# A change to a kernel

A Trainium2 kernel in raw Bass. Each change is traced through the code before it is run; then its result is given, and at the end why.

## The inputs

From the reference program:

~~~python
D_MODEL = 1024
BATCH = 1
SEQ = 512
DEPTH = 2
CHUNK = 64
MEM_LEN = 256
N_A_LAYERS = DEPTH // 2
N_B_LAYERS = DEPTH - N_A_LAYERS
MEM_HEADS = 4
MEM_HEAD_DIM = 64
MEM_W = MEM_HEADS * MEM_HEAD_DIM
MAIN_W = D_MODEL - MEM_W
CONV_W = MAIN_W
CONV_K = 3
DIFF_HEAD_DIM = 64
DIFF_HEADS = MAIN_W // (2 * DIFF_HEAD_DIM)
DIFF_QK = DIFF_HEADS * DIFF_HEAD_DIM
ROPE_DIM = DIFF_HEAD_DIM // 4
ROPE_THETA = 500000.0
D_FF = 4 * D_MODEL
Q_BLOCK = 128
EPS = 1e-6
SUBLN_EPS = 1e-5
DEPTH_2 = 1
D_MIX = D_MODEL
CONV_CH = D_MIX // 2
CONV_GROUPS = 8
CONV_WIDTH = 31
SB_HEADS = 8
SB_HEAD_DIM = 64
SB_WIDTH = SB_HEADS * SB_HEAD_DIM
D_FF_2 = int(math.ceil((8 * D_MODEL / 3) / 256) * 256)
IN_COLS = 2 * CONV_CH + 3 * SB_WIDTH
_drawn_inputs = setup_inputs
def setup_inputs(seed=0):
    out = dict(first_inputs(seed))
    for name, value in second_inputs(seed + 1).items():
        if name != "x":
            out[name + "_2"] = value
    return out
def setup_inputs(seed=0):
    import zlib
    import numpy as np
    out = dict(_drawn_inputs(seed))
    spreads = {}
    factors = {'norm_mlp': 3.811,
     'b_q_norm': 8.0,
     'b_subln': 45.368,
     'kv_norm': 5.144,
     'k_norm': 8.0,
     'mem_norm': 8.0,
     'mem_q_norm': 8.0,
     'mem_k_norm': 8.0,
     'conv_b_2': 22.424,
     'conv_ln_g_2': 117.511,
     'conv_ln_b_2': 200.0,
     'g_pre_mix_2': 8.0,
     'attn_norm_g_2': 64.0,
     'g_post_mix_2': 31.494,
     'g_pre_ffn_2': 24.734,
     'g_post_ffn_2': 34.996}
    for name, (base, spread) in spreads.items():
        noise = np.random.default_rng([zlib.crc32(name.encode()), seed]).standard_normal(out[name].shape)
        drawn = base * np.exp(spread * noise) if base else spread * noise
        out[name] = __import__('jax').numpy.asarray(drawn.astype(out[name].dtype))
    for name, factor in factors.items():
        out[name] = (out[name] * factor).astype(out[name].dtype)
    return out
~~~

## The kernel

This version passes the check below. Parts that the changes do not touch are left out, as marked.

~~~python
import math
import numpy as np
import concourse.bass as bass
from concourse import mybir
ALU = mybir.AluOpType
ACT = mybir.ActivationFunctionType
AX = mybir.AxisListType
F32 = mybir.dt.float32
F32R = mybir.dt.float32r
BF16 = mybir.dt.bfloat16
S = 512
D = 1024
EPS = 1e-6
SUBLN_EPS = 1e-5
LAM_INIT = 0.8 - 0.6 * math.exp(-0.3)
N_RAW = 4
N_SPLIT = 3
BASE = 16512
NEG = -1e30
COLS = {}
def pack(inp):
    parts, at = [], 0
    def put(name, v):
        nonlocal at
        v = np.asarray(v).reshape(-1, 128)
        COLS[name] = at
        at += v.shape[0]
        parts.append(v)
# ... lines 29 to 60 left out
    def __init__(self, eng):
        self.eng, self.used, self.sem, self.val = eng, False, None, None
def named(waits):
    if waits is None:
        return []
    if isinstance(waits, Tok):
        return [waits]
    return [t for w in waits for t in named(w)]
class Place:
    def __init__(self):
        self.busy, self.readers = False, []
    def own(self):
        assert not self.busy
        self.busy = True
        return self.readers
    def give(self, *readers):
        assert self.busy
        self.busy, self.readers = False, list(readers)
def run(steps):
    for _ in steps:
        pass
def weave(units, main=None, per=1, newest_first=False):
    units, flying = list(units), []
    while units or flying or main is not None:
        if units:
            flying.append(units.pop(0))
        for u in (flying[::-1] if newest_first else list(flying)):
            if next(u, "end") == "end":
                flying.remove(u)
        for _ in range(per):
            if main is not None and next(main, "end") == "end":
                main = None
class Prog:
    def __init__(self):
        self.q = {e: [] for e in ("tensor", "vector", "scalar", "gpsimd", "sync")}
    def op(self, eng, fn, *wait):
        t = Tok(eng)
        flat = named(wait)
        for w in flat:
            w.used = True
        self.q[eng].append((fn, flat, t))
        return t
    def pe(self, fn, *w):
        return self.op("tensor", fn, *w)
    def dve(self, fn, *w):
        return self.op("vector", fn, *w)
    def act(self, fn, *w):
        return self.op("scalar", fn, *w)
    def pool(self, fn, *w):
        return self.op("gpsimd", fn, *w)
    def dma(self, eng, out, in_, sem, *w):
        t = self.op(eng, lambda e: e.dma_start(out, in_), *w)
        sem[1] += 16
        t.sem, t.val, t.used = sem[0], sem[1], True
        return t
    def emit(self, nc, sems, block):
# ... lines 117 to 122 left out
        def program(eng):
            def run(e):
                seen = {}
                for fn, waits, t in self.q[eng]:
# ... lines 127 to 136 left out
                    if i is not None and t.sem is not None:
                        i.then_inc(t.sem, 16 if t.sem is not sems[eng] else 1)
            return run
        block.tensor(program("tensor"))
# ... lines 141 to 144 left out
def build(nc, cols, ins, out):
    P = Prog()
    pe, dve, act, pool = P.pe, P.dve, P.act, P.pool
    sem_n = [0]
    def sem():
        sem_n[0] += 1
        return [nc.alloc_semaphore(f"d{sem_n[0]}"), 0]
    top = [BASE]
    names = [0]
    def place(shape, dt, offset):
        names[0] += 1
        return nc.alloc_sbuf_tensor_at(f"sb{names[0]}", shape, dt, offset=offset)
    def size(shape, dt):
        n = int(np.prod(shape[1:])) * (2 if dt == BF16 else 4)
        return (n + 31) // 32 * 32
    def sb(shape, dt=F32):
        t = place(shape, dt, top[0])
        top[0] += size(shape, dt)
        assert top[0] <= 229344, top[0]
        return t
    banks = [nc.alloc_psum_tensor(f"ps{b}", [128, 512], F32) for b in range(8)]
    bank = [Place() for _ in range(8)]
    X = sb([128, 4, D])
    Ah, Al = sb([128, 8, S], F32R), sb([128, 8, S], F32R)
    a_off, b_off = top[0] - 32768, top[0]
    Bh, Bl = sb([128, 8, S], F32R), sb([128, 8, S], F32R)
    RAW = [sb([128, 1024]) for _ in range(N_RAW)]
    WH = [sb([128, 1024], F32R) for _ in range(N_SPLIT)]
    WL = [sb([128, 1024], F32R) for _ in range(N_SPLIT)]
    CON = sb([128, 2 * 128 + 64])
    COL = sb([128, ins["pack"].shape[1]])
    NTRI, NONE_ = sb([128, 128], F32R), sb([128, 128], F32R)
    IDB, CHB = sb([128, 128], BF16), sb([128, 128], BF16)
    STB = sb([128, 256], BF16)
    HALF = sb([128, 2])
    RB = sb([128, S])
    RS = sb([128, 64])
    HST = sb([128, 64])
    SM = sb([128, 4, 48])
    r_off = top[0]
    r_size = 229344 - r_off
    IDENT = CON[:, 0:128]
    ONES = CON[:, 128:256]
    def col(name, j=0, n=1):
        return COL[:, cols[name] + j:cols[name] + j + n]
    def region(off=None):
        at = [r_off if off is None else off]
        def take(shape, dt=F32):
            t = place(shape, dt, at[0])
            at[0] += size(shape, dt)
            assert at[0] <= 229344, at[0]
            return t
        take.at = at
        return take
    SQ = place([128, D], F32, 229344 - 4096)
    r_end = 229344 - 4096
    sq = Place()
# ... lines 202 to 216 left out
    def slab(w, r0, kt, c0, nc_):
        slabs.append((w[r0:r0 + kt * 128, c0:c0 + nc_].rearrange("(k p) c -> p k c", p=128), kt, nc_))
    def full(w, c0, n, rows=8):
        for c in range(c0, c0 + n, 512):
            for k in range(0, rows, 2):
                slab(w, k * 128, 2, c, 512)
    W = ins
# ... lines 224 to 247 left out
    FG = (8, 8, 6)
# ... lines 249 to 255 left out
    NSLAB = len(slabs)
# ... lines 257 to 261 left out
    def load_next():
        i = state["load"]
        if i >= NSLAB:
            return
        src, kt, n = slabs[i]
        w = split_of[i - N_RAW] if i >= N_RAW else []
        dst = RAW[i % N_RAW][:, 0:kt * n].rearrange("p (k c) -> p k c", k=kt)
        loaded[i] = P.dma("sync", dst, src, raw_sem[i % N_RAW], w)
        state["load"] += 1
# ... lines 271 to 274 left out
        _, kt, n = slabs[i]
# ... lines 276 to 285 left out
    def use_slab():
        i = state["use"]
        while state["split"] <= i:
            split_part()
        state["use"] += 1
        return i, WH[i % N_SPLIT], WL[i % N_SPLIT], split_of[i]
    def mm3(ps, lh, ll, rh, rl, start, stop, waits=(), skip=False):
        k = dict(skip_group_check=True) if skip else {}
        pe(lambda e: e.matmul(ps, lh, rh, start=start, stop=False, **k), *waits)
        pe(lambda e: e.matmul(ps, lh, rl, start=False, stop=False, **k))
        return pe(lambda e: e.matmul(ps, ll, rh, start=False, stop=stop, **k))
# ... lines 297 to 333 left out
    sm_place = [Place() for _ in range(4)]
    def rsqrt_a(src, n, scale, eps, *wait):
        z = turn_of["sm"] % 4
        turn_of["sm"] += 1
        assert n <= 16
        v, r, q = (SM[:, z, 16 * j:16 * j + n] for j in range(3))
        old = sm_place[z].own()
        t = dve(lambda e: e.tensor_scalar(v, src, scale, eps, ALU.mult, ALU.add), wait, old)
        a = act(lambda e: e.activation(r, v, ACT.Ln), t, old)
        a = act(lambda e: e.activation(q, r, ACT.Exp, scale=-0.5), a)
        return z, v, r, q, a
    def rsqrt_b(dst, half, *wait):
        z, v, r, q, a = half
        u = dve(lambda e: e.tensor_tensor(r, q, q, ALU.mult), a)
        u = dve(lambda e: e.scalar_tensor_tensor(r, r, -0.5, v, ALU.mult, ALU.mult), u)
        u = dve(lambda e: e.scalar_tensor_tensor(dst, r, 1.5, q, ALU.add, ALU.mult), u, wait)
        sm_place[z].give(u)
        return u
    def rsqrt(dst, src, n, scale, eps, *wait):
        return rsqrt_b(dst, rsqrt_a(src, n, scale, eps, *wait), *wait)
    aux_banks = [4, 5, 6, 7]
    def aux():
        b = aux_banks[turn_of["aux"] % len(aux_banks)]
        turn_of["aux"] += 1
        return b
    def spread(dst, rs_ap, n, rs_tok, *wait):
        b = aux()
        old = bank[b].own()
        for j in range(n):
            t = pe(lambda e, j=j: e.transpose(banks[b][:, 128 * j:128 * j + 128],
                                              rs_ap[:, j:j + 1].broadcast_to([128, 128]), IDENT),
                   rs_tok, old, c_con)
        u = act(lambda e: e.activation(dst, banks[b][:, 0:128 * n], ACT.Copy), t, wait)
        bank[b].give(u)
        return u
    def turn(srcs, dh, dl, gain, waits, free_of, shape=None):
        b = aux()
        old = bank[b].own()
        for j, (s, w) in enumerate(zip(srcs, waits)):
            t = pe(lambda e, j=j, s=s: e.transpose(banks[b][:, 128 * j:128 * j + 128], s, IDENT), w, old, c_con)
        ps = banks[b][:, 0:128 * len(srcs)]
        if shape:
            ps = ps.rearrange("p (a b) -> p a b", a=shape)
        if gain is None:
            u = act(lambda e: e.activation(dh, ps, ACT.Copy), t, free_of)
            v = dve(lambda e: e.tensor_tensor(dl, ps, dh.bitcast(F32), ALU.subtract), u, free_of)
        else:
            u = act(lambda e: e.activation(dh, ps, ACT.Copy, scale=gain), t, free_of, c_col)
            v = dve(lambda e: e.scalar_tensor_tensor(dl, ps, gain, dh.bitcast(F32), ALU.mult, ALU.subtract),
                    u, free_of)
        bank[b].give(v)
        return [u, v]
    def turned(src, tok, dh, dl, gain, free_of, tiles=4):
        return [turn([src[:, t, 128 * k:128 * k + 128] for t in range(tiles)],
                     dh[:, k, 0:128 * tiles], dl[:, k, 0:128 * tiles], col(gain, k), tok, free_of)
                for k in range(8)]
    def split(h, l, src, tok, free_of=(), hi="scalar", lo="vector"):
        if hi == "scalar":
            a = act(lambda e: e.activation(h, src, ACT.Copy), tok, free_of)
        else:
            a = P.op(hi, lambda e: e.tensor_copy(h, src), tok, free_of)
        b = P.op(lo, lambda e: e.tensor_tensor(l, src, h.bitcast(F32), ALU.subtract), a, tok, free_of)
        return [a, b]
    def squares(src, dst, tok, *wait):
        t = act(lambda e: e.activation(SQ[:, :], src, ACT.Square, accum_out=dst), tok, sq.own(), wait)
        sq.give(t)
        return t
    rs_used, rb_used = [[]], [[]]
    def norm_stats(tok, bcast=True):
        s = [squares(X[:, t, :], RS[:, 4 + t:5 + t], tok[t], rs_used[0]) for t in range(4)]
        r = rsqrt(RS[:, 0:4], RS[:, 4:8], 4, 1.0 / D, EPS, s, rs_used[0])
        if not bcast:
            return r, None
        return r, spread(RB[:, :], RS[:, 0:4], 4, r, rb_used[0])
    def head_norm(src, heads, tok, place, scratch, out):
        while place.busy:
            yield
        old = place.own()
# ... lines 412 to 414 left out
        half = rsqrt_a(st[:, heads:2 * heads], heads, 1.0 / 64, EPS, b)
# ... lines 416 to 422 left out
    HSQ = take([128, 12, 64])
    KS = take([128, 2, 2, 256])
    x_off = take.at[0]
    MEMX = take([128, 2, D])
    mem_l = P.dma("scalar", MEMX[:, :, :], ins["mem"][0].rearrange("(t p) d -> p t d", p=128), sem())
    for _ in range(N_RAW):
# ... lines 429 to 433 left out
    def small_scratch(hsq):
        return [(Place(), (hsq[:, 4 * z:4 * z + 4, :], HST[:, 24 + 8 * z:32 + 8 * z])) for z in range(2)]
# ... lines 436 to 440 left out
        def evac(t, b, tok, l=l):
            k = act(lambda e: e.activation(KS[:, l, t, :], banks[b][:, 0:256], ACT.Copy,
                                           scale=RS[:, 8 + t:9 + t]), tok, r_mem)
            v = act(lambda e: e.activation(VMh[l][:, t, :], banks[b][:, 256:512], ACT.Copy,
                                           scale=RS[:, 8 + t:9 + t]), tok)
            w = dve(lambda e: e.scalar_tensor_tensor(VMl[l][:, t, :], banks[b][:, 256:512], RS[:, 8 + t:9 + t],
                                                     VMh[l][:, t, :].bitcast(F32), ALU.mult, ALU.subtract), v, k)
            bank[b].give(w)
            ks_t[l, t] = k
            VMt[l] = [VMt[l], v, w]
# ... lines 451 to 454 left out
    def mem_keys(l, sets):
        n = [[None], [None]]
        for t in range(2):
            yield from head_norm(KS[:, l, t, :].rearrange("p (h d) -> p h d", h=4), 4, ks_t[l, t],
                                 sets[t][0], sets[t][1], n[t])
        yield
        KMt[l] = [turn([KS[:, l, t, 128 * p:128 * p + 128] for t in range(2)], KMh[l][:, p, :], KMl[l][:, p, :],
                       col(f"memk{l}"), [n[0][0], n[1][0]], []) for p in range(2)]
    def mem_queries(QS, c0, tok, i, qh, ql, tile0, l, free_of, sets, done):
        n = [None]
        yield from head_norm(QS[:, i, c0:c0 + 256].rearrange("p (h d) -> p h d", h=4), 4, tok[i],
                             sets[i % 2][0], sets[i % 2][1], n)
        yield
        done[i] = turn([QS[:, i, c0:c0 + 128], QS[:, i, c0 + 128:c0 + 256]],
                       qh[:, tile0:tile0 + 2, 128 * i:128 * i + 128], ql[:, tile0:tile0 + 2, 128 * i:128 * i + 128],
                       col(f"memq{l}"), [n[0], n[0]], free_of, shape=2)
    def mem_attention(l, QMh, QMl, qm, bufs, cc_h, cc_l, cc_free, outs, gone=()):
        MX, EX, PH, PL, OM = bufs
        ex, mx, om, ph = [Place(), Place()], [Place() for _ in range(4)], [Place(), Place()], Place()
        parts = {}
        def unit(u):
# ... lines 476 to 480 left out
            M = MX[:, m4, :]
# ... lines 482 to 536 left out
            if p == 1:
# ... lines 538 to 540 left out
                om[y].give(w)
                outs.extend(w)
        return [unit(u) for u in range(8)]
    rs2 = [None]
    def add_residual(n, scale, done):
        def evac(t, b, tok):
            x = X[:, t, 512 * n:512 * n + 512]
            if scale is None:
                u = dve(lambda e: e.tensor_tensor(x, banks[b][:, :], x, ALU.add), tok, x_tok[t])
            else:
                u = dve(lambda e: e.scalar_tensor_tensor(x, banks[b][:, :], RS[:, scale + t:scale + t + 1], x,
                                                         ALU.mult, ALU.add), tok, x_tok[t], rs2[0])
            bank[b].give(u)
            done[t].append(u)
        return evac
    def into_residual(xh, xl, ready, scale):
        done = [[] for _ in range(4)]
        for n in range(2):
            run(gemm_n(xh, xl, ready, 8, add_residual(n, scale, done)))
        x_tok[:] = done
    def mlp(l, tk):
        T1, T2 = tk([128, 2, S]), tk([128, 2, S])
        t1, t2 = [Place(), Place()], [Place(), Place()]
        a_free = released[state["use"] - 1]
        ready = turned(X, x_tok, Ah, Al, f"mlp{l}", [a_free])
        h_free = [a_free]
        for g in range(4):
            hr = []
            for m in range(8):
                got = [None]
                run(gemm_t(Ah, Al, ready, got))
                if g == 0 and m == 1:
                    r, _ = norm_stats(x_tok, bcast=False)
                    rs2[0] = dve(lambda e: e.tensor_tensor(RS[:, 16:20], RS[:, 0:4], RS[:, 0:4], ALU.mult), r)
# ... lines 575 to 578 left out
                bank[b].give(u)
                v = pool(lambda e, z=z: e.tensor_tensor(T2[:, z, :], T1[:, z, :], T1[:, z, :], ALU.mult),
                         u, t2[z].own())
                t1[z].give(v)
                w = split(Bh[:, m, :], Bl[:, m, :], T2[:, z, :], v, h_free)
                t2[z].give(w)
                hr.append(w)
# ... lines 586 to 589 left out
    Y, G = take([128, 2, S]), take([128, 2, S])
    QS = take([128, 4, 256])
# ... lines 592 to 597 left out
    def evac(t, b, tok):
        qs_t[t] = act(lambda e: e.activation(QS[:, t, :], banks[b][:, 0:256], ACT.Copy, scale=RS[:, t:t + 1]),
                      tok, r_x)
        bank[b].give(qs_t[t])
# ... lines 602 to 604 left out
    cc0 = []
    pu, p3, py, pg = ([Place(), Place()] for _ in range(4))
    def conv_gates():
        for j in range(6):
# ... lines 609 to 612 left out
            for dst in (U1, U2):
# ... lines 614 to 619 left out
                yield
            u3 = pool(lambda e, z=z: e.tensor_tensor(U3[:, z, 2:S + 2], U1[:, z, :], U2[:, z, :], ALU.mult),
                      uv, p3[z].own(), z0)
            pu[z].give(u3)
            y = dve(lambda e, z=z, j=j: e.tensor_scalar(Y[:, z, :], U3[:, z, 0:S], col("conv3", j), None, ALU.mult),
                    u3, c_col, py[z].own())
            for q in (1, 2):
                y = dve(lambda e, z=z, j=j, q=q: e.scalar_tensor_tensor(
                    Y[:, z, :], U3[:, z, q:q + S], col("conv3", 6 * q + j), Y[:, z, :], ALU.mult, ALU.add), y)
            p3[z].give(y)
            yield from gemm_t(Ah, Al, a_ready, got)
# ... lines 631 to 634 left out
            rb_used[0] = [g]
            g2 = pool(lambda e, z=z: e.tensor_tensor(G[:, z, :], G[:, z, :], Y[:, z, :], ALU.mult), g, y)
            py[z].give(g2)
            w = split(Bh[:, j, :], Bl[:, j, :], G[:, z, :], g2, [mem_gemm_done])
            pg[z].give(w)
            cc0.append(w)
# ... lines 641 to 652 left out
    take = region()
    Vh, Vl = take([128, 4, 768], F32R), take([128, 4, 768], F32R)
    st_off = take.at[0]
    KT_ = take([128, 4, 768])
    QT_ = take([128, 4, D])
    take = region(st_off + 32768)
    GQ, GK = take([128, 64]), take([128, 64])
    LAM = take([128, 272])
    MX = take([128, 4, 8])
    e1_off = take.at[0]
    HSQ = take([128, 12, 64])
    TR = take([128, 12, 16])
    PLm = take([128, 512], F32R)
    r_end1 = r_end - 8192
    EXm = take([128, 2, 512])
    assert take.at[0] <= r_end1, (take.at[0], r_end1, r_off)
    PHm = place([128, 512], F32R, r_end)
    OMm = place([128, 2, 256], F32, r_end + 2048)
    gq = P.dma("gpsimd", GQ[:, :], ins["b_q_norm"].broadcast_to([128, 64]), sem(), x_tok)
    gk = P.dma("gpsimd", GK[:, :], ins["k_norm"].rearrange("(a b) -> a b", a=1).broadcast_to([128, 64]), sem(), x_tok)
    lm = P.dma("gpsimd", LAM[:, 0:256], ins["b_lam"].rearrange("a b c -> a (b c)").broadcast_to([128, 256]), sem(),
               x_tok)
    a_ready = turned(X, x_tok, Ah, Al, "mix1", a_free)
    r_x, _ = norm_stats(x_tok, bcast=False)
    q_t = [[] for _ in range(4)]
    def evac_q(n):
        def evac(t, b, tok):
            u = act(lambda e: e.activation(QT_[:, t, 512 * n:512 * n + 512], banks[b][:, :], ACT.Copy,
                                           scale=RS[:, t:t + 1]), tok, r_x, x_tok)
            bank[b].give(u)
            q_t[t].append(u)
        return evac
# ... lines 685 to 687 left out
    for q in range(2):
        t = dve(lambda e, q=q: e.tensor_tensor(LAM[:, 128 * q:128 * q + 64], LAM[:, 128 * q:128 * q + 64],
                                               LAM[:, 128 * q + 64:128 * q + 128], ALU.mult), lm, t)
        t = dve(lambda e, q=q: e.tensor_reduce(LAM[:, 256 + q:257 + q], LAM[:, 128 * q:128 * q + 64], AX.X, ALU.add), t)
    t = act(lambda e: e.activation(LAM[:, 258:260], LAM[:, 256:258], ACT.Exp), t)
    t = dve(lambda e: e.tensor_tensor(LAM[:, 260:261], LAM[:, 258:259], LAM[:, 259:260], ALU.subtract), t)
    lam = dve(lambda e: e.tensor_scalar(LAM[:, 261:262], LAM[:, 260:261], LAM_INIT, -1.0, ALU.add, ALU.mult), t)
    sg = dve(lambda e: e.tensor_scalar(LAM[:, 262:263], col("subln"), 1.0 - LAM_INIT, None, ALU.mult), c_col, lm)
    NLAM, SUBG = LAM[:, 261:262], LAM[:, 262:263]
    run(gemm_n(Ah, Al, a_ready, 8, evac_q(1)))
    a_free = [released[state["use"] - 1]]
    QTh = place([128, 8, S], F32R, a_off)
    QTl = place([128, 8, S], F32R, a_off + 16384)
    v_tok = []
    k_t = [[] for _ in range(4)]
    def evac_kv(n):
        def evac(t, b, tok):
# ... lines 705 to 707 left out
            if kc:
                u = act(lambda e: e.activation(KT_[:, t, 512 * n:512 * n + kc], banks[b][:, 0:kc], ACT.Copy,
                                               scale=r), tok, r_x, x_tok)
                k_t[t].append(u)
                us.append(u)
            if kc < 512:
                a, z = 512 * n + kc - 768, 512 * n + 512 - 768
                h, l_ = Vh[:, t, a:z], Vl[:, t, a:z]
                p_ = banks[b][:, kc:512]
                u = act(lambda e: e.activation(h, p_, ACT.Copy, scale=r), tok, r_x, x_tok)
                v = dve(lambda e: e.scalar_tensor_tensor(l_, p_, r, h.bitcast(F32), ALU.mult, ALU.subtract), u, us)
                v_tok.extend([u, v])
                us = [u, v]
            bank[b].give(us)
# ... lines 722 to 724 left out
    def keys_values():
        for n in range(3):
            yield from gemm_n(Bh, Bl, b_ready, 8, evac_kv(n))
    rope_place = Place()
    tr = Place()
    def rope_norm(buf, t, gain, gtok, tok, need, done):
        while len(tok[t]) < need:
            yield
        v = buf[:, t, 0:768].rearrange("p (h d) -> p h d", h=12)
        n = [None]
        yield from head_norm(v, 12, tok[t], rope_place, (HSQ[:, :, :], HST[:, 0:24]), n)
        g = pool(lambda e: e.tensor_tensor(v, v, gain.unsqueeze(1).broadcast_to([128, 12, 64]), ALU.mult), n, gtok)
        yield
        while tr.busy:
            yield
        old = tr.own()
        cs = CON[:, 256 + 16 * t:264 + 16 * t].unsqueeze(1).broadcast_to([128, 12, 8])
        sn = CON[:, 264 + 16 * t:272 + 16 * t].unsqueeze(1).broadcast_to([128, 12, 8])
        x1, x2 = v[:, :, 0:8], v[:, :, 8:16]
        a = dve(lambda e: e.tensor_tensor(TR[:, :, 0:8], x1, sn, ALU.mult), g, old)
        b = dve(lambda e: e.tensor_tensor(TR[:, :, 8:16], x2, sn, ALU.mult), g, old)
        c = dve(lambda e: e.tensor_tensor(x1, x1, cs, ALU.mult), g, a)
        d = dve(lambda e: e.tensor_tensor(x2, x2, cs, ALU.mult), g, b)
        f = dve(lambda e: e.tensor_tensor(x1, x1, TR[:, :, 8:16], ALU.subtract), c, b)
        h = dve(lambda e: e.tensor_tensor(x2, x2, TR[:, :, 0:8], ALU.add), d, a)
        tr.give(f, h)
        done[t] = [f, h]
    qt_tok = [None] * 4
    def queries(t):
        n = [None] * 4
        yield from rope_norm(QT_, t, GQ[:, :], gq, q_t, 2, n)
        yield
        qt_tok[t] = [turn([QT_[:, t, 128 * (a + j):128 * (a + j) + 128] for j in range(c)],
                          QTh[:, a:a + c, 128 * t:128 * t + 128], QTl[:, a:a + c, 128 * t:128 * t + 128],
                          None, [n[t]] * c, a_free, shape=c) for a, c in ((0, 4), (4, 2))]
    k_n = [None] * 4
    qm, mo = [None] * 4, []
    CCh = place([128, 8, S], F32R, st_off)
    CCl = place([128, 8, S], F32R, st_off + 16384)
    sets = [(Place(), (PLm_scr, HST[:, 24 + 8 * z:32 + 8 * z])) for z, PLm_scr in
            ((0, EXm[:, 0, 0:256].rearrange("p (h d) -> p h d", h=4)),
             (1, EXm[:, 1, 0:256].rearrange("p (h d) -> p h d", h=4)))]
    late_free = []
    def mem_units():
        while any(x is None for x in qt_tok) or any(x is None for x in qm):
            yield
        late_free.extend([qt_tok, qm])
        sq_old = [sq.own(), sets[0][0].own(), sets[1][0].own()]
        us = mem_attention(1, QTh[:, 6:8, :], QTl[:, 6:8, :], qm, (MX, EXm, PHm, PLm, OMm), CCh, CCl,
                           [late_free], mo, sq_old)
        flying = []
        while us or flying:
            if us:
                flying.append(us.pop(0))
            for u in list(flying):
                if next(u, "end") == "end":
                    flying.remove(u)
            yield
        sq.give(mo)
    aux_banks[:] = [6]
    weave([g for t in range(4) for g in (mem_queries(QT_, 768, q_t, t, QTh, QTl, 6, 1, a_free, sets, qm),
                                         queries(t))]
          + [mem_units()] + [rope_norm(KT_, t, GK[:, :], gk, k_t, 2, k_n) for t in range(4)],
          keys_values(), per=1)
    b_free = [released[state["use"] - 1]]
    KTh = place([128, 6, S], F32R, b_off)
    KTl = place([128, 6, S], F32R, b_off + 12288)
    stage_free = [late_free]
    mem_gone = [mo]
    E1 = place([128, 2, 512], F32, e1_off)
    E2 = place([128, 2, 512], F32, b_off + 24576)
    PTh = place([128, 2, 512], F32R, b_off + 28672)
    PTl = place([128, 2, 512], F32R, a_off + 28672)
    ON = place([128, 512], F32, r_end)
    kt_tok = {}
    def key_turn(a):
        kt_tok[a] = turn([KT_[:, t, 128 * a:128 * a + 128] for t in range(4)], KTh[:, a, :], KTl[:, a, :],
                         None, k_n, b_free)
        late_free.append(kt_tok[a])
    def diff_attention(outs):
        e_p, p_p, s_p = ([Place(), Place()] for _ in range(3))
        mx = [Place() for _ in range(4)]
        on = Place()
        def unit(u):
            h, i = u // 4, u % 4
            z, m4 = u % 2, u % 4
            nk = 128 * (i + 1)
            r = slice(64 * (h % 2), 64 * (h % 2) + 64)
            M = MX[:, m4, :]
            if u == 0:
                key_turn(0)
                key_turn(3)
            if i == 1 and h in (0, 2):
                key_turn(h // 2 + 1)
                key_turn(h // 2 + 4)
            while mx[m4].busy or bank[2 * z].busy or bank[2 * z + 1].busy:
                yield
            old = mx[m4].own()
            m = []
            for w in range(2):
                b = 2 * z + w
                tile = h // 2 + 3 * w
                mm3(banks[b][:, 0:nk], QTh[r, tile, 128 * i:128 * i + 128], QTl[r, tile, 128 * i:128 * i + 128],
                    KTh[r, tile, 0:nk], KTl[r, tile, 0:nk], True, False, (qt_tok[i], kt_tok[tile], bank[b].own()))
                t = pe(lambda e, b=b: e.matmul(banks[b][:, nk - 128:nk], IDB[:, :], CHB[:, :],
                                               start=False, stop=True), c_b)
                m.append(dve(lambda e, w=w, b=b: e.tensor_reduce(M[:, w:w + 1], banks[b][:, 0:nk], AX.X,
                                                                 ALU.max), t, old, mem_gone))
            m = dve(lambda e: e.tensor_scalar(M[:, 2:4], M[:, 0:2], -0.125, None, ALU.mult), m)
            yield
            while e_p[z].busy:
                yield
            old = e_p[z].own()
            x = []
            for w, E in ((0, E1), (1, E2)):
                b = 2 * z + w
                x.append(act(lambda e, w=w, E=E, b=b: e.activation(E[:, z, 0:nk], banks[b][:, 0:nk], ACT.Exp,
                                                                   bias=M[:, 2 + w:3 + w], scale=0.125,
                                                                   accum_out=M[:, 4 + w:5 + w]),
                             m, old, b_free, k_n, mem_gone))
                bank[b].give(x[-1])
            rr = dve(lambda e: e.reciprocal(M[:, 6:8], M[:, 4:6]), x)
            r2 = dve(lambda e: e.tensor_scalar(M[:, 7:8], M[:, 7:8], NLAM, None, ALU.mult), rr, lam)
            g = dve(lambda e: e.tensor_scalar(E2[:, z, 0:nk], E2[:, z, 0:nk], M[:, 7:8], None, ALU.mult), r2, x)
            c = dve(lambda e: e.scalar_tensor_tensor(E1[:, z, 0:nk], E1[:, z, 0:nk], M[:, 6:7], E2[:, z, 0:nk],
                                                     ALU.mult, ALU.add), g, rr)
            mx[m4].give(c)
            yield
            while p_p[z].busy:
                yield
            b = aux()
            old = bank[b].own()
            for j in range(i + 1):
                t = pe(lambda e, j=j: e.transpose(banks[b][:, 128 * j:128 * j + 128],
                                                  E1[:, z, 128 * j:128 * j + 128], IDENT), c, old)
            e_p[z].give(t)
            old = p_p[z].own()
            hi = act(lambda e: e.activation(PTh[:, z, 0:nk], banks[b][:, 0:nk], ACT.Copy), t, old, b_free, mem_gone)
            lo = dve(lambda e: e.tensor_tensor(PTl[:, z, 0:nk], banks[b][:, 0:nk], PTh[:, z, 0:nk].bitcast(F32),
                                               ALU.subtract), hi, old, mem_gone)
            bank[b].give(lo)
            yield
            ob = 6 + h % 2
            old = bank[ob].own() if i == 0 else []
            for kb in range(i + 1):
                a = slice(128 * kb, 128 * kb + 128)
                t = mm3(banks[ob][:, 128 * i:128 * i + 128], PTh[:, z, a], PTl[:, z, a],
                        Vh[:, kb, 128 * h:128 * h + 128], Vl[:, kb, 128 * h:128 * h + 128],
                        kb == 0, kb == i, (hi, lo, v_tok, old))
            p_p[z].give(t)
            if i < 3:
                return
            yield
            while on.busy or rope_place.busy:
                yield
            old = [on.own(), rope_place.own(), sq.own(), mem_gone]
            o3 = banks[ob][:, :].rearrange("p (i d) -> p i d", i=4)
            on3 = ON[:, :].rearrange("p (i d) -> p i d", i=4)
            s = act(lambda e: e.activation(ON[:, :], banks[ob][:, :], ACT.Square), t, old)
            q = dve(lambda e: e.tensor_reduce(HST[:, 4:8], on3, AX.X, ALU.add), s, old)
            half = rsqrt_a(HST[:, 4:8], 4, 1.0 / 128, SUBLN_EPS, q)
            yield
            rq = rsqrt_b(HST[:, 0:4], half, old)
            o = dve(lambda e: e.tensor_tensor(on3, o3, HST[:, 0:4].unsqueeze(2).broadcast_to([128, 4, 128]),
                                              ALU.mult), rq, s)
            rope_place.give(o)
            bank[ob].give(o)
            yield
            outs[h] = turn([ON[:, 128 * j:128 * j + 128] for j in range(4)], CCh[:, h, :], CCl[:, h, :], SUBG,
                           [o] * 4, [late_free, sg])
            on.give(outs[h])
            sq.give(outs[h])
        return [unit(u) for u in range(24)]
    aux_banks[:] = [4, 5]
    co = [None] * 6
    weave(diff_attention(co), newest_first=True)
    aux_banks[:] = [4, 5, 6, 7]
    into_residual(CCh, CCl, co + [mo, mo], None)
    mlp(1, region())
    a_free = [released[state["use"] - 1]]
    take = region()
    QZh, QZl = take([128, 4, S], F32R), take([128, 4, S], F32R)
    KZh, KZl = take([128, 4, S], F32R), take([128, 4, S], F32R)
    VZh, VZl = take([128, 4, S], F32R), take([128, 4, S], F32R)
    GL = take([128, 4, S + 30])
    CV = take([128, 4, S])
    t4_off = take.at[0]
    T4 = take([128, 2, S])
    TM = take([128, 2, S])
    assert take.at[0] <= r_end, (take.at[0], r_end)
    a_ready = turned(X, x_tok, Ah, Al, "pre_mix", a_free)
    r_x, rb = norm_stats(x_tok)
    gz = dve(lambda e: e.memset(GL[:, :, 0:30], 0.0), x_tok)
    t4 = [Place(), Place()]
    tm = [Place(), Place()]
    gl = []
    got = [None]
    cv = [None] * 4
    N_SLOW = 16
    slow = [(0, q) for q in range(31)] + [(2, q) for q in range(N_SLOW)]
    taps = [(j, q) for j in (1, 3) for q in range(31)] + [(2, q) for q in range(N_SLOW, 31)]
    def tap(n):
        for _ in range(min(n, len(taps))):
            j, q = taps.pop(0)
            if q == 0:
                cv[j] = dve(lambda e, j=j: e.tensor_scalar(CV[:, j, :], GL[:, j, 0:S], col("convw", j),
                                                           col("convb", j), ALU.mult, ALU.add), gl[j])
            else:
                cv[j] = dve(lambda e, j=j, q=q: e.scalar_tensor_tensor(
                    CV[:, j, :], GL[:, j, q:q + S], col("convw", 4 * q + j), CV[:, j, :], ALU.mult, ALU.add), cv[j])
    def slow_tap(n):
        for _ in range(min(n, len(slow))):
            j, q = slow.pop(0)
            z = q % 2
            if q == 0:
                cv[j] = act(lambda e, j=j: e.activation(CV[:, j, :], GL[:, j, 0:S], ACT.Identity,
                                                        bias=col("convb", j), scale=col("convw", j)), gl[j])
                continue
            m = act(lambda e, j=j, q=q, z=z: e.activation(TM[:, z, :], GL[:, j, q:q + S], ACT.Copy,
                                                     scale=col("convw", 4 * q + j)), gl[j], tm[z].own())
            cv[j] = pool(lambda e, j=j, z=z: e.tensor_tensor(CV[:, j, :], CV[:, j, :], TM[:, z, :], ALU.add), m, cv[j])
            tm[z].give(cv[j])
    def paced(steps):
        for _ in steps:
            if gl:
                slow_tap(2)
            if len(gl) > 1:
                tap(2)
        if gl:
            slow_tap(1)
        if len(gl) > 1:
            tap(2)
    for j in range(4):
# ... lines 958 to 963 left out
        g = act(lambda e, z=z: e.activation(T4[:, z, :], T4[:, z, :], ACT.Sigmoid), g)
        g = pool(lambda e, z=z: e.tensor_tensor(T4[:, z, :], T4[:, z, :], RB[:, :], ALU.mult), g)
        paced(gemm_t(Ah, Al, a_ready, got))
        b, t = got[0]
# ... lines 968 to 974 left out
    for j in range(8):
        z = j % 2
        paced(gemm_t(Ah, Al, a_ready, got))
        b, t = got[0]
        sc = 0.125 if j < 4 else 1.0
        g = dve(lambda e, b=b, z=z, sc=sc: e.scalar_tensor_tensor(T4[:, z, :], banks[b][:, :], sc, RB[:, :],
                                                                  ALU.mult, ALU.mult), t, t4[z].own())
        bank[b].give(g)
        dh, dl = (QZh, QZl) if j < 4 else (KZh, KZl)
        w = split(dh[:, j % 4, :], dl[:, j % 4, :], T4[:, z, :], g, x_tok)
        t4[z].give(w)
        qk[j // 4] += w
    rb_used[0] = [g]
    vz = []
    def evac_v(t, b, tok):
        r = RS[:, t:t + 1]
        u = act(lambda e: e.activation(VZh[:, t, :], banks[b][:, :], ACT.Copy, scale=r), tok, r_x, x_tok)
        v = dve(lambda e: e.scalar_tensor_tensor(VZl[:, t, :], banks[b][:, :], r, VZh[:, t, :].bitcast(F32),
                                                 ALU.mult, ALU.subtract), u)
        bank[b].give(v)
        vz.extend([u, v])
    for _ in gemm_n(Ah, Al, a_ready, 8, evac_v):
# ... lines 997 to 1002 left out
    OFF = [0, 512, 896, 1152]
    ZOF = (0, 512, 896)
    ZN = (512, 384, 512)
    NC = 1408
    SPh, SPl, ATh, ATl = (place([128, NC], F32R, a_off + 4 * NC * q) for q in range(4))
    LNs = [place([128, NC], F32, a_off + 16 * NC), place([128, NC], F32, t4_off)]
    OSs = [place([128, S], F32, a_off + 20 * NC + 2048 * q) for q in range(2)]
    TT = place([128, NC], F32, t4_off + 4 * NC)
    OQ = SQ[:, 0:512]
    TN = SQ[:, 512:1024]
    t4_gone = [[p.own() for p in t4], [p.own() for p in tm]]
    sp_p, at_p, tt_p = Place(), Place(), Place()
    ln_p, os_p = [Place(), Place()], [Place(), Place()]
    b_gone = [x_tok, a_free]
    M2h, M2l = Bh, Bl
    mready = [None] * 8
    ln_of, sp_of, r_of, at_of = {}, {}, {}, {}
    def zap(z, c):
        o = 256 * (c == 3)
        return banks[3 * z + min(c, 2)][:, o:o + S - QS0[c]]
    def logits(u):
        z, p = u % 2, u // 2
        r = slice(64 * (u % 2), 64 * (u % 2) + 64)
        olds = [bank[3 * z + q].own() for q in range(3)]
        zt = {}
        for c in range(4):
            mm3(zap(z, c), KZh[r, p, 128 * c:128 * c + 128], KZl[r, p, 128 * c:128 * c + 128],
                QZh[r, p, QS0[c]:S], QZl[r, p, QS0[c]:S], c != 3, False, (qk, olds[min(c, 2)]), skip=True)
            m = 256 if c == 3 else 128
            zt[min(c, 2)] = pe(lambda e, c=c, m=m: e.matmul(zap(z, c)[:, 0:m], IDB[:, :], STB[:, 256 - m:256],
                                                            start=False, stop=False, skip_group_check=True), c_b)
        L = LNs[z]
        old = ln_p[z].own()
        ab = [act(lambda e, q=q: e.activation(L[:, ZOF[q]:ZOF[q] + ZN[q]], banks[3 * z + q][:, 0:ZN[q]], ACT.Abs),
                  zt[q], old, a_free, t4_gone, b_gone) for q in range(3)]
        v = act(lambda e: e.activation(L[:, :], L[:, :], ACT.Exp, scale=-1.0), ab)
        ln_of[u] = (v, ab)
    def softplus(u):
        z = u % 2
        L = LNs[z]
        v, ab = ln_of[u]
        v = act(lambda e: e.activation(L[:, :], L[:, :], ACT.Ln, bias=1.0), v)
        s = [dve(lambda e, q=q: e.scalar_tensor_tensor(L[:, ZOF[q]:ZOF[q] + ZN[q]], banks[3 * z + q][:, 0:ZN[q]],
                                                       0.0, L[:, ZOF[q]:ZOF[q] + ZN[q]], ALU.max, ALU.add),
                 v, ab) for q in range(3)]
        w = split(SPh[:, :], SPl[:, :], L[:, :], s, [sp_p.own(), a_free], hi="vector")
        ln_p[z].give(w)
        sp_of[u] = (w, s)
    def between(u):
        z = u % 2
        w, s = sp_of[u]
        for q, part in enumerate((SPh, SPl)):
            for b in (3, 2, 1, 0):
                for c in range(b, 4):
                    lhs = NTRI if c == b else NONE_
                    t = pe(lambda e, c=c, lhs=lhs, part=part, b=b, q=q: e.matmul(
                        zap(z, b)[:, QS0[c] - QS0[b]:], lhs[:, :], part[:, OFF[c]:OFF[c] + S - QS0[c]],
                        start=False, stop=(c == 3 and q == 1), skip_group_check=True), w[q], s, c_r)
        sp_p.give(t)
        r_of[u] = t
    def weights_of(u):
        z = u % 2
        old = tt_p.own()
        ex = []
        for q in range(3):
            ex.append(act(lambda e, q=q: e.activation(TT[:, ZOF[q]:ZOF[q] + ZN[q]], banks[3 * z + q][:, 0:ZN[q]],
                                                      ACT.Exp), r_of[u], old, a_free, t4_gone))
            bank[3 * z + q].give(ex[-1])
        at_of[u] = ex
    def weights_split(u):
        at_of[u] = split(ATh[:, :], ATl[:, :], TT[:, :], at_of[u], [at_p.own(), a_free], hi="vector", lo="gpsimd")
        tt_p.give(at_of[u])
    def values(u):
        h, p = u % 2, u // 2
        old = bank[6].own()
        for c in range(4):
            t = mm3(banks[6][:, QS0[c]:S], VZh[:, c, 128 * p:128 * p + 128],
                    VZl[:, c, 128 * p:128 * p + 128], ATh[:, OFF[c]:OFF[c] + S - QS0[c]],
                    ATl[:, OFF[c]:OFF[c] + S - QS0[c]], c == 0, c == 3, (at_of[u], vz, old))
        at_p.give(t)
        of[u] = t
    def keep(u):
        r = slice(64 * (u % 2), 64 * (u % 2) + 64)
        OS = OSs[u // 2 % 2]
        if u % 2 == 0:
            of["old"] = os_p[u // 2 % 2].own()
        of[u] = act(lambda e: e.activation(OS[r, :], banks[6][r, :], ACT.Copy), of[u], of["old"], a_free)
        bank[6].give(of[u])
    def head_pair(p):
        OS = OSs[p % 2]
        o = [of[2 * p], of[2 * p + 1]]
        old = sq.own()
        s = act(lambda e: e.activation(OQ, OS[:, :], ACT.Square), o, old)
        yield
        b = aux()
        old_b = bank[b].own()
        for t in range(4):
            q = pe(lambda e, t=t: e.matmul(banks[b][:, 2 * t:2 * t + 2], OQ[:, 128 * t:128 * t + 128], HALF[:, :],
                                           start=True, stop=True), s, old_b, c_h)
        old_r = rope_place.own()
        half = rsqrt_a(banks[b][:, 0:8], 8, 1.0 / 64, EPS, q)
        rq = rsqrt_b(HST[:, 0:8], half, old_r)
        bank[b].give(rq)
        yield
        w = act(lambda e: e.activation(TN.rearrange("p (a b) -> p a b", a=8),
                                       HST[:, 0:8].unsqueeze(2).broadcast_to([128, 8, 64]), ACT.Copy), rq, old)
        rope_place.give(w)
        yield
        b = aux()
        old_b = bank[b].own()
        for t in range(4):
            q = pe(lambda e, t=t: e.transpose(banks[b][:, 128 * t:128 * t + 128], TN[:, 128 * t:128 * t + 128],
                                              IDENT), w, old_b)
        n = dve(lambda e: e.scalar_tensor_tensor(TN, banks[b][:, :], col("attng", p), OS[:, :], ALU.mult, ALU.mult),
                q, o, old, s)
        bank[b].give(n)
        os_p[p % 2].give(n)
        mready[4 + p] = split(M2h[:, 4 + p, :], M2l[:, 4 + p, :], TN, n, b_gone, hi="vector")
        sq.give(mready[4 + p])
    of = {}
    def channel_sums(src, tok):
        b = aux()
        old = bank[b].own()
        for j in range(4):
            q = pe(lambda e, j=j: e.matmul(banks[b][:, :], ONES, src[:, j, :], start=j == 0, stop=j == 3),
                   tok[j], old, c_con)
        return b, q
    def layer_norm():
        b, t = channel_sums(CV, cv)
        dd = [dve(lambda e, j=j: e.scalar_tensor_tensor(CV[:, j, :], banks[b][:, :], -1.0 / 512, CV[:, j, :],
                                                        ALU.mult, ALU.add), t, cv[j]) for j in range(4)]
        bank[b].give(dd)
        yield
        q = [act(lambda e, j=j: e.activation(GL[:, j, 0:S], CV[:, j, :], ACT.Square), dd[j], cv) for j in range(4)]
        yield
        b, t = channel_sums(GL[:, :, 0:S], q)
        v, r, g = GL[:, 0, 0:S], GL[:, 1, 0:S], GL[:, 2, 0:S]
        u = dve(lambda e: e.tensor_scalar(v, banks[b][:, :], 1.0 / 512, EPS, ALU.mult, ALU.add), t)
        bank[b].give(u)
        yield
        a = act(lambda e: e.activation(r, v, ACT.Ln), u)
        a = act(lambda e: e.activation(g, r, ACT.Exp, scale=-0.5), a)
        yield
        u = dve(lambda e: e.tensor_tensor(r, g, g, ALU.mult), a)
        u = dve(lambda e: e.scalar_tensor_tensor(r, r, -0.5, v, ALU.mult, ALU.mult), u)
        u = dve(lambda e: e.scalar_tensor_tensor(v, r, 1.5, g, ALU.add, ALU.mult), u)
        ln_out.extend(dve(lambda e, j=j: e.tensor_tensor(CV[:, j, :], CV[:, j, :], v, ALU.mult), u, dd[j], q[j])
                      for j in range(4))
# ... lines 1151 to 1189 left out
    F = take([128, 4, D])
    GP = take([128, D])
    T5 = take([128, 2, S])
    T6 = take([128, 2, S])
    TF = take([128, 4, D])
# ... lines 1195 to 1199 left out
    def evac_f(n, mode, ready):
# ... lines 1201 to 1215 left out
        return evac
    def post(scale):
        def ready(t):
            a = RS[:, 36 + 2 * t:37 + 2 * t]
# ... lines 1220 to 1240 left out
    for i, _ in enumerate(gemm_n(M2h, M2l, mready, 8, evac_f(0, 0, post(None)))):
# ... lines 1242 to 1283 left out
    sems = {e: nc.alloc_semaphore(f"s_{e}") for e in P.q}
    with nc.Block() as block:
        P.emit(nc, sems, block)
_W = ["w_kv", "a_w_in", "b_w_q", "w_mem_kv", "w_o", "w_up", "w_down", "w_in_2", "w_out_2", "w_gate_2", "w_up_2",
      "w_down_2", "x", "mem", "b_q_norm", "k_norm", "b_lam", "g_post_mix_2", "g_post_ffn_2"]
def kernel(**inputs):
# ... lines 1290 to 1296 left out
    ins = {n: nc.dram_tensor(f"in_{n}", a.shape, mybir.dt.from_np(a.dtype), kind="ExternalInput").ap()
           for n, a in host.items()}
    out = nc.dram_tensor("out_0", (1, S, D), F32, kind="ExternalOutput").ap()
# ... lines 1300 to 1303 left out
~~~

## The check

Each version is built for the chip and then run in the instruction-level simulator with its race detector on. The run must end, and the outputs must be finite and agree with the reference within bounds. A version can fail by a data race, a semaphore race, a deadlock, NaN or inf, wrong values, a read of memory that it has not written, or a refusal by the build. The simulator fills memory that was never written with NaN and refuses most reads of bytes that still belong to an earlier tile.

## Change 1, to the kernel above

~~~diff
--- before.py
+++ after.py
@@ -793,18 +793,22 @@
     mem_gone = [mo]
     E1 = place([128, 2, 512], F32, e1_off)
     E2 = place([128, 2, 512], F32, b_off + 24576)
-    PTh = place([128, 2, 512], F32R, b_off + 28672)
-    PTl = place([128, 2, 512], F32R, a_off + 28672)
-    ON = place([128, 512], F32, r_end)
+    PTs = [(place([128, 2, 256], F32R, a_off + 12288), place([128, 2, 256], F32R, a_off + 14336)),
+           (place([128, 4, 256], F32R, b_off + 28672), place([128, 4, 256], F32R, a_off + 28672))]
+    OV, OQ = place([128, 512], F32, r_end), place([128, 512], F32, r_end + 2048)
+    OR, OG = place([128, 512], F32, e1_off + 4096), place([128, 512], F32, e1_off + 6144)
     kt_tok = {}
     def key_turn(a):
         kt_tok[a] = turn([KT_[:, t, 128 * a:128 * a + 128] for t in range(4)], KTh[:, a, :], KTl[:, a, :],
                          None, k_n, b_free)
         late_free.append(kt_tok[a])
     def diff_attention(outs):
-        e_p, p_p, s_p = ([Place(), Place()] for _ in range(3))
+        e_p, p_p = ([Place(), Place()] for _ in range(2))
         mx = [Place() for _ in range(4)]
         on = Place()
+        pads = [dve(lambda e, p=p, c=c: e.memset(p[:, c, 0:128].bitcast(F32), 0.0), b_free, mem_gone, qt_tok)
+                for c, ps in ((1, PTs[0]), (3, PTs[1])) for p in ps]
+        evacs = {}
         def unit(u):
             h, i = u // 4, u % 4
             z, m4 = u % 2, u % 4
@@ -845,12 +849,13 @@
                 bank[b].give(x[-1])
             rr = dve(lambda e: e.reciprocal(M[:, 6:8], M[:, 4:6]), x)
             r2 = dve(lambda e: e.tensor_scalar(M[:, 7:8], M[:, 7:8], NLAM, None, ALU.mult), rr, lam)
-            g = dve(lambda e: e.tensor_scalar(E2[:, z, 0:nk], E2[:, z, 0:nk], M[:, 7:8], None, ALU.mult), r2, x)
+            g = act(lambda e: e.activation(E2[:, z, 0:nk], E2[:, z, 0:nk], ACT.Copy, scale=M[:, 7:8]), r2, x)
             c = dve(lambda e: e.scalar_tensor_tensor(E1[:, z, 0:nk], E1[:, z, 0:nk], M[:, 6:7], E2[:, z, 0:nk],
                                                      ALU.mult, ALU.add), g, rr)
             mx[m4].give(c)
             yield
-            while p_p[z].busy:
+            w, k = i // 2, i % 2
+            while k == 0 and p_p[w].busy:
                 yield
             b = aux()
             old = bank[b].own()
@@ -858,40 +863,49 @@
                 t = pe(lambda e, j=j: e.transpose(banks[b][:, 128 * j:128 * j + 128],
                                                   E1[:, z, 128 * j:128 * j + 128], IDENT), c, old)
             e_p[z].give(t)
-            old = p_p[z].own()
-            hi = act(lambda e: e.activation(PTh[:, z, 0:nk], banks[b][:, 0:nk], ACT.Copy), t, old, b_free, mem_gone)
-            lo = dve(lambda e: e.tensor_tensor(PTl[:, z, 0:nk], banks[b][:, 0:nk], PTh[:, z, 0:nk].bitcast(F32),
-                                               ALU.subtract), hi, old, mem_gone)
+            if k == 0:
+                evacs[h, w] = [p_p[w].own(), pads, b_free, mem_gone, qt_tok]
+            old = evacs[h, w][0:5]
+            ps = banks[b][:, 0:nk].rearrange("p (c q) -> p c q", c=i + 1)
+            PTh, PTl = PTs[w]
+            dh, dl = PTh[:, 0:i + 1, 128 * k:128 * k + 128], PTl[:, 0:i + 1, 128 * k:128 * k + 128]
+            hi = act(lambda e: e.activation(dh, ps, ACT.Copy), t, old)
+            lo = dve(lambda e: e.tensor_tensor(dl, ps, dh.bitcast(F32), ALU.subtract), hi, old)
             bank[b].give(lo)
+            evacs[h, w] += [hi, lo]
+            if k == 0:
+                return
             yield
             ob = 6 + h % 2
-            old = bank[ob].own() if i == 0 else []
+            old = bank[ob].own() if i == 1 else []
             for kb in range(i + 1):
-                a = slice(128 * kb, 128 * kb + 128)
-                t = mm3(banks[ob][:, 128 * i:128 * i + 128], PTh[:, z, a], PTl[:, z, a],
-                        Vh[:, kb, 128 * h:128 * h + 128], Vl[:, kb, 128 * h:128 * h + 128],
-                        kb == 0, kb == i, (hi, lo, v_tok, old))
-            p_p[z].give(t)
+                t = mm3(banks[ob][:, 256 * w:256 * w + 256], Vh[:, kb, 128 * h:128 * h + 128],
+                        Vl[:, kb, 128 * h:128 * h + 128], PTh[:, kb, :], PTl[:, kb, :],
+                        kb == 0, kb == i, (evacs[h, w], v_tok, old))
+            p_p[w].give(t)
             if i < 3:
                 return
             yield
-            while on.busy or rope_place.busy:
+            while on.busy or sq.busy:
                 yield
-            old = [on.own(), rope_place.own(), sq.own(), mem_gone]
-            o3 = banks[ob][:, :].rearrange("p (i d) -> p i d", i=4)
-            on3 = ON[:, :].rearrange("p (i d) -> p i d", i=4)
-            s = act(lambda e: e.activation(ON[:, :], banks[ob][:, :], ACT.Square), t, old)
-            q = dve(lambda e: e.tensor_reduce(HST[:, 4:8], on3, AX.X, ALU.add), s, old)
-            half = rsqrt_a(HST[:, 4:8], 4, 1.0 / 128, SUBLN_EPS, q)
-            yield
-            rq = rsqrt_b(HST[:, 0:4], half, old)
-            o = dve(lambda e: e.tensor_tensor(on3, o3, HST[:, 0:4].unsqueeze(2).broadcast_to([128, 4, 128]),
-                                              ALU.mult), rq, s)
-            rope_place.give(o)
-            bank[ob].give(o)
-            yield
-            outs[h] = turn([ON[:, 128 * j:128 * j + 128] for j in range(4)], CCh[:, h, :], CCl[:, h, :], SUBG,
-                           [o] * 4, [late_free, sg])
+            old = [on.own(), sq.own(), mem_gone, k_n]
+            s = act(lambda e: e.activation(OQ[:, :], banks[ob][:, :], ACT.Square), t, old)
+            yield
+            b = aux()
+            q = pe(lambda e: e.matmul(banks[b][:, :], ONES, OQ[:, :], start=True, stop=True), s, bank[b].own())
+            v = dve(lambda e: e.tensor_scalar(OV[:, :], banks[b][:, :], 1.0 / 128, SUBLN_EPS, ALU.mult, ALU.add),
+                    q, old)
+            bank[b].give(v)
+            a = act(lambda e: e.activation(OR[:, :], OV[:, :], ACT.Ln), v, old)
+            g = act(lambda e: e.activation(OG[:, :], OR[:, :], ACT.Exp, scale=-0.5), a, old)
+            a = pool(lambda e: e.tensor_tensor(OR[:, :], OG[:, :], OG[:, :], ALU.mult), g)
+            yield
+            a = dve(lambda e: e.scalar_tensor_tensor(OR[:, :], OR[:, :], -0.5, OV[:, :], ALU.mult, ALU.mult), a)
+            a = dve(lambda e: e.scalar_tensor_tensor(OV[:, :], OR[:, :], 1.5, OG[:, :], ALU.add, ALU.mult), a)
+            a = dve(lambda e: e.scalar_tensor_tensor(OQ[:, :], banks[ob][:, :], SUBG, OV[:, :], ALU.mult, ALU.mult),
+                    a, s, sg, q)
+            bank[ob].give(a)
+            outs[h] = split(CCh[:, h, :], CCl[:, h, :], OQ[:, :], a, late_free, lo="gpsimd")
             on.give(outs[h])
             sq.give(outs[h])
         return [unit(u) for u in range(24)]
~~~

### Trace

1. The diff, hunk by hunk.
 - Buffers: `PTh`, `PTl`, `ON` go. `PTs[0]` is two 2048-byte buffers at a_off+12288 and a_off+14336. `PTs[1]` is two 4096-byte buffers at b_off+28672 and a_off+28672. `OV` is at r_end, `OQ` at r_end+2048, `OR` and `OG` at e1_off+4096 and +6144.
 - `s_p` goes; `pads` (four DVE memsets) and the dict `evacs` come in.
 - The E2 scaling by M[:,7:8] moves from DVE to ACT.
 - `w, k = i // 2, i % 2`: two query blocks share one buffer; the evacuation goes to dh, dl.
 - The value product has its operands exchanged, 256 columns per group in bank `ob`.
 - The sub-norm uses a matmul with `ONES` into a second `b = aux()`, a Pool square, and `split` in place of `turn`; `rope_place` is no longer owned.

2. Do the new buffers lie on live bytes? `QTh` tiles 6 and 7 are a_off+12288 to +16384 and `QTl` tiles 6 and 7 are a_off+28672 to +32768; only memory attention reads them. `KTl` ends at b_off+24576 and `E2` at b_off+28672. The pads and `evacs` wait on `b_free, mem_gone, qt_tok`, so these places are free. `OR` and `OG` cover bytes of `PLm` and `EXm` (HSQ 3072, TR 768, PLm 2048, EXm from e1_off+5888 to +9984); `old = [on.own(), sq.own(), mem_gone, k_n]` covers those users.

3. Is every byte of a probability buffer written? For w=0, i=0 writes chunk 0, columns 0:128; i=1 writes chunks 0 and 1, columns 128:256; chunk 1, columns 0:128 is the pad. For w=1, i=2 writes chunks 0..2 and i=3 chunks 0..3, with chunk 3, columns 0:128 the pad. No write goes to the pads later, so they stay zero. The product waits on `evacs[h, w]`, which holds both hi and lo pairs.

4. Is the exchanged product right? lhsT is V [key, d] and rhs is [key, query], so the output is [d, query], 256 columns at 256*w. The w=0 group ends before w=1 starts, and the two use disjoint columns; the Trainium skill says that a first matmul clears written-bits over the bank, not data, so the finished half survives. ACT with a [P,1] scale, and Pool with SBUF operands only, are legal.

5. Place bookkeeping under `weave(..., newest_first=True)`: unit u runs its logits at trip u, exps at u+1, transposes at u+2, product at u+3, square at u+4, `ONES` matmul at u+5, end at u+6. `p_p[0]` is owned at trip 4h+2, given at 4h+4 and owned again at 4h+6. `on` and `sq` are held from 4h+7 to 4h+9, next at 4h+11. No unit stalls, so deadlock closes.

6. When are lambdas evaluated? `self.q[eng].append((fn, flat, t))` stores the function, and `program` walks `self.q[eng]` only when `P.emit` runs at the end of `build`. Free names in a lambda therefore have their final value. Which new names are rebound?

7. `OQ`: `build` later says `OQ = SQ[:, 0:512]`, and SQ starts at 229344-4096 = r_end. So every `OQ` in the diff's lambdas is emitted at r_end, on `OV`'s bytes. Does that harm? s writes, q reads, v waits on q before overwriting with the variance. The last product reads `OV` and writes `OQ` at the same elements on the same instruction. `OQ[:, :]` in the `split` call is evaluated at once, however: it is the original tensor at r_end+2048, not what the lambda writes.

8. Follow that: `split(CCh[:, h, :], CCl[:, h, :], OQ[:, :], a, ...)` runs while the generator runs, before `build` reaches `OQ = SQ[:, 0:512]`, so `src` is at r_end+2048 to +4096. The final `scalar_tensor_tensor` is emitted with the late `OQ`, at r_end. The split then reads bytes that no new instruction writes; they still hold `OMm` (placed at r_end+2048) from memory attention. All heads would get wrong, finite values in CCh and CCl. This is a certain fault of values.

9. `b` in `unit`: the transposes use `lambda e, j=j: e.transpose(banks[b]...` with `b` free, and the diff adds a second `b = aux()` in the same generator for i=3. `ps` is taken at once with the first `b`. So a unit with i=3 emits its transposes into the second bank. Do the two agree? `aux_banks` is [4, 5], and the turn counter alternates.

10. Middle head, unit 4h+3: its transposes take count n at trip 4h+5. Then units 4h+4, 4h+5, 4h+6 take n+1, n+2, n+3 at trips 4h+6, 4h+7, 4h+8 (newest first), and the `ONES` call takes n+4. `key_turn` runs in the unit with i=1 at trip 4h+5, before this unit's turn. n and n+4 have one parity: same bank, no harm for h=0..4.

11. Last head, unit 23: nothing follows. At trip 24 the order is unit 23 exps, unit 22 transposes (count k), unit 19 `ONES` (k+1). At trip 25 unit 23 transposes take k+2, and at trip 28 its `ONES` takes k+3. The parities differ. The transposes of unit 23 are emitted into the bank of k+3, which is unit 19's `ONES` bank, while hi and lo read the bank of k+2, which holds unit 22's data.

12. Is that write ordered after unit 19's read `v` (DVE `tensor_scalar` on that bank)? The transposes wait on c of unit 23, queued on DVE before that `v`, and on `old` of the other bank, which is lo of unit 22, also queued before it. `IDENT` adds nothing, and no PE instruction queued between waits on `v`. On PE these transposes come directly after unit 19's matmul, which is what `v` waits on. So PE writes the bank while DVE reads it: an unordered write after read, and a PSUM bank conflict, which the Trainium skill says the hardware does not arbitrate.

13. Does step 8 also give a race? The split reads r_end+2048 after `a`; nothing new writes there, and the earlier writers are ordered by `mem_gone`. It gives wrong values only.

14. Weighing: the space, pads and places close. Two late-bound names fail: `OQ` gives stale data in every head, seen only when the outputs are compared; `b` gives an unordered PE write against a DVE read at the last head, which the race detector meets during the run, before that comparison. The forecast is a data race, with wrong values behind it.

Verdict before the run: it fails with a data race (chance of passing: 3 in 100).

### Result

The version read memory that it had not written, or went out of bounds.

~~~text
RuntimeError: Attempt to read data for sbuf tensor sb82_130 (id: 87) accessed memory that's potentially conflicting with
  - sb68_116 (line 156, 
~~~

## Trying a fix

Step 8 found it. By placement order sb82 and sb68 are likely `OQ` and `OMm`, 14 `place` calls apart, both at r_end+2048. The split reads bytes still owned by `OMm`, because its late-bound writer uses `SQ`. Step 9's rebound `b` is the same slip.

~~~diff
--- before.py
+++ after.py
@@ -796,5 +796,5 @@
     PTs = [(place([128, 2, 256], F32R, a_off + 12288), place([128, 2, 256], F32R, a_off + 14336)),
            (place([128, 4, 256], F32R, b_off + 28672), place([128, 4, 256], F32R, a_off + 28672))]
-    OV, OQ = place([128, 512], F32, r_end), place([128, 512], F32, r_end + 2048)
+    OV, ON = place([128, 512], F32, r_end), place([128, 512], F32, r_end + 2048)
     OR, OG = place([128, 512], F32, e1_off + 4096), place([128, 512], F32, e1_off + 6144)
     kt_tok = {}
@@ -890,11 +890,11 @@
                 yield
             old = [on.own(), sq.own(), mem_gone, k_n]
-            s = act(lambda e: e.activation(OQ[:, :], banks[ob][:, :], ACT.Square), t, old)
-            yield
-            b = aux()
-            q = pe(lambda e: e.matmul(banks[b][:, :], ONES, OQ[:, :], start=True, stop=True), s, bank[b].own())
-            v = dve(lambda e: e.tensor_scalar(OV[:, :], banks[b][:, :], 1.0 / 128, SUBLN_EPS, ALU.mult, ALU.add),
+            s = act(lambda e: e.activation(ON[:, :], banks[ob][:, :], ACT.Square), t, old)
+            yield
+            nb = aux()
+            q = pe(lambda e: e.matmul(banks[nb][:, :], ONES, ON[:, :], start=True, stop=True), s, bank[nb].own())
+            v = dve(lambda e: e.tensor_scalar(OV[:, :], banks[nb][:, :], 1.0 / 128, SUBLN_EPS, ALU.mult, ALU.add),
                     q, old)
-            bank[b].give(v)
+            bank[nb].give(v)
             a = act(lambda e: e.activation(OR[:, :], OV[:, :], ACT.Ln), v, old)
             g = act(lambda e: e.activation(OG[:, :], OR[:, :], ACT.Exp, scale=-0.5), a, old)
@@ -903,8 +903,8 @@
             a = dve(lambda e: e.scalar_tensor_tensor(OR[:, :], OR[:, :], -0.5, OV[:, :], ALU.mult, ALU.mult), a)
             a = dve(lambda e: e.scalar_tensor_tensor(OV[:, :], OR[:, :], 1.5, OG[:, :], ALU.add, ALU.mult), a)
-            a = dve(lambda e: e.scalar_tensor_tensor(OQ[:, :], banks[ob][:, :], SUBG, OV[:, :], ALU.mult, ALU.mult),
+            a = dve(lambda e: e.scalar_tensor_tensor(ON[:, :], banks[ob][:, :], SUBG, OV[:, :], ALU.mult, ALU.mult),
                     a, s, sg, q)
             bank[ob].give(a)
-            outs[h] = split(CCh[:, h, :], CCl[:, h, :], OQ[:, :], a, late_free, lo="gpsimd")
+            outs[h] = split(CCh[:, h, :], CCl[:, h, :], ON[:, :], a, late_free, lo="gpsimd")
             on.give(outs[h])
             sq.give(outs[h])
~~~

`ON` is not reassigned in the printed lines, so the square, the sum, the product and the split all name the buffer at r_end+2048. With `nb` apart from `b`, the transposes of unit 23 stay in the bank that `ps` reads. Space, places and bank turns are unchanged. The old `on` and `sq` readers cover reuse by the next head. What remains is an unprinted rebinding of another name, or an ordering fault in later heads that the early stop hid. Chance of passing: 87 in 100.

The patched version passed the check.

The patch cures the stale read: the complete run, not made on a chip, confirms that `ON` gives the writers and the split one tensor. It adds no wait and gives up no part of the change. The first run stopped before the case of `nb`, and no run tested that hunk alone. The numbering of `sb82` and `sb68` rests on printed distances, and the absolute count was not checked. `OV`, `OR` and `OG` are still looked up late.

## Why change 1 failed

The rule comes from Python: a free name in a stored lambda is looked up when the lambda is called, here in `P.emit` after the last binding, while an argument such as `OQ[:, :]` in the `split` call is evaluated at once. Before the change the deferred lambdas here named `ON`, which the printed lines never rebind, and `b` was bound by `aux()` only once per unit. A chip would be harmed, by the code: the split would copy memory attention's leftovers into `CCh` and `CCl` (not run).

The trace in hindsight. Step 14 went wrong. Step 8 had the cause, even "they still hold `OMm`", but closed with "a certain fault of values", and step 13 with "It gives wrong values only." The stated check refuses most reads of bytes that still belong to an earlier tile, this one among them, so the outputs could not be compared.

Step 14 then put the race first without comparing trip numbers. By step 5's schedule head 0 queues its split at trip 9, while the transposes of unit 23 come at trip 25. The refused read was certain and far earlier.

Steps 9 to 12 survive a recount. No run showed that second fault; the patched version lacks it, since `nb` leaves `b` alone.

To carry over. When a change binds a name that deferred lambdas use, search the whole function that owns the name for its other bindings, and compare the one in force when the lambdas are called with the one that uses evaluated at once take. Most reads that then land on another tensor's leftover bytes are refused by this simulator before any values are compared.
